# A change to a kernel

A Trainium2 kernel in Tile. Each change is traced through the code before it is run; then its result is given, and at the end why.

## The inputs

From the reference program:

~~~python
D_MODEL = 1024
BATCH = 1
SEQ = 512
DEPTH = 2
DEC_BATCH = 1
DEC_SEQ = 256
PAST_LEN = 128
GRID_W = 64
CHUNK = 128
A_WIDTH = D_MODEL // 2
A_GROUPS = 4
A_GROUP_DIM = A_WIDTH // A_GROUPS
NA_HEADS = 8
NA_HEAD_DIM = (D_MODEL - A_WIDTH) // NA_HEADS
NA_WIDTH = NA_HEADS * NA_HEAD_DIM
NA_KH_MAX = 8
NA_KW = 16
DIFF_HEADS = 8
DIFF_HEAD_DIM = D_MODEL // DIFF_HEADS // 2
DIFF_WIDTH = DIFF_HEADS * 2 * DIFF_HEAD_DIM
D_FF = 4 * D_MODEL
Q_BLOCK = 128
LN_EPS = 1e-5
DEEPNORM_ALPHA = (2 * DEPTH) ** 0.25
DEEPNORM_BETA = (8 * DEPTH) ** -0.25
kernel_name = "hybrid_gmlp_natten_diffattn_encoder"
_first_inputs = setup_inputs
_narrow_inputs = setup_inputs
~~~

The reference program's inputs, by name, type and shape:

~~~text
x_prompt: float32 [1, 512, 1024]
x_sample: float32 [1, 256, 1024]
l0_w_in: float32 [1024, 2560]
l0_w_out: float32 [1024, 1024]
l0_gate_ln_g: float32 [512]
l0_gate_ln_b: float32 [512]
l0_w_spatial: float32 [4, 128, 128]
l0_b_spatial: float32 [4, 128]
l0_na_rpb: float32 [8, 15, 31]
l0_ln1_g: float32 [1024]
l0_ln1_b: float32 [1024]
l0_w_ff1: float32 [1024, 4096]
l0_w_ff2: float32 [4096, 1024]
l0_ln2_g: float32 [1024]
l0_ln2_b: float32 [1024]
l1_w_in: float32 [1024, 3072]
l1_w_out: float32 [1024, 1024]
l1_lambda_q1: float32 [64]
l1_lambda_k1: float32 [64]
l1_lambda_q2: float32 [64]
l1_lambda_k2: float32 [64]
l1_subln_g: float32 [128]
l1_ln1_g: float32 [1024]
l1_ln1_b: float32 [1024]
l1_w_ff1: float32 [1024, 4096]
l1_w_ff2: float32 [4096, 1024]
l1_ln2_g: float32 [1024]
l1_ln2_b: float32 [1024]
~~~

## The kernel

This version passes the check below. Parts that the changes do not touch are left out, as marked.

~~~python
import math
from contextlib import ExitStack
import numpy as np
import concourse.bass as bass
import concourse.tile as tile
from concourse import mybir
from concourse.masks import make_identity
F32 = mybir.dt.float32
F32R = mybir.dt.float32r
AF = mybir.ActivationFunctionType
ALU = mybir.AluOpType
P = 128
D = 1024
NK = 8
NP, NS = 512, 256
NT = NP + NS
TT = NT // P
SPANS = [(0, 384), (384, 768)]
THIRDS = [(0, 256), (256, 512), (512, 768)]
NHEAD = 8
DH = 64
GRID_W = 64
KW = 16
RPB_R, RPB_C = 15, 31
BLK = (16, 32)
ROWS = (8, 4)
ROWLEN = (64, 128)
PAD = (17, 48)
RPB_ROWS = (15, 7)
DFF = 4096
EPS = 1e-5
ALPHA = 4.0 ** 0.25
LAM_INIT = 0.8 - 0.6 * math.exp(-0.3)
BIG = 1e30
HALVES = ((slice(0, DH), slice(DH, P)), (slice(DH, P), slice(0, DH)))
def flat(*lists):
    return [q for l in lists for q in l]
def weave(main, fill, held=0, free=0, lead=1.0, pre=0, ready=lambda fn: True):
    total_m, total_f = sum(c for c, _ in main), sum(c for c, _ in fill)
    done, i = 0.0, 0
    used = 0.0
    while used < pre and i < len(fill):
        used += fill[i][0]
        fill[i][1]()
        i += 1
    for n, (c, fn) in enumerate(main):
        fn()
        done += c
        while i < (len(fill) if n + 1 >= held else min(free, len(fill))) and used * total_m < done * total_f * lead and ready(fill[i][1]):
            used += fill[i][0]
            fill[i][1]()
            i += 1
    for _, fn in fill[i:]:
        fn()
def run(jobs):
    for _, fn in jobs:
        fn()
class Trunk:
    def __init__(self, ctx, tc, a, outs):
        self.ctx, self.tc, self.nc, self.a, self.outs = ctx, tc, tc.nc, a, outs
        nc = self.nc
        keep = ctx.enter_context(tc.tile_pool(name="keep", bufs=1))
        self.keep = keep
        self.psum = ctx.enter_context(
            tc.tile_pool(name="psum", bufs=1, space=bass.MemoryType.PSUM))
        self.small = ctx.enter_context(tc.tile_pool(name="small", bufs=1))
        self.wpool = ctx.enter_context(tc.tile_pool(name="wpool", bufs=1))
        self.xH = keep.tile([P, NK, NT], F32R, name="xh")
        self.xL = keep.tile([P, NK, NT], F32R, name="xl")
        self.nat = [keep.tile([P, D], F32, name=f"nat{t}") for t in range(TT)]
        self.ident = keep.tile([P, P], F32, name="ident")
        make_identity(nc, self.ident)
        self.eps = keep.tile([P, 1], F32, name="eps")
        nc.vector.memset(self.eps, EPS)
        self.inv = keep.tile([P, 1], F32, name="inv")
        nc.vector.memset(self.inv, -1.0 / D)
        self.half = keep.tile([P, 1], F32, name="half")
        nc.vector.memset(self.half, -0.5)
        self.n = 0
        self.ph = ""
        self.turns = []
        self.turning = self.turn
        self.hpool = ctx.enter_context(tc.tile_pool(name="hscr", bufs=1, space=bass.MemoryType.DRAM))
        self.edge = ctx.enter_context(tc.tile_pool(name="edge", bufs=1, side="right"))
        self.edge.tile([P, 8], F32, name="edge")
    def uid(self, s):
        self.n += 1
        return f"{s}{self.ph}_{self.n}"
    def bank(self, tag="ps"):
        return self.psum.tile([P, 512], F32, tag=tag, name=self.uid(tag), bufs={"ps": 3, "pa": 5}[tag])
    def stat(self, w=1):
        return self.small.tile([P, w], F32, tag=f"st{w}", name=self.uid("st"), bufs={1: 24, 2: 4, 6: 4}[w])
    def tok(self, t):
        return slice(t * P, (t + 1) * P)
    def mm3(self, ps, lh, ll, rh, rl, start, stop, more=False):
        kw = dict(skip_group_check=True) if more else {}
        mm = self.nc.tensor.matmul
        mm(ps, lh, rh, start=start, stop=False, **kw)
        mm(ps, lh, rl, start=False, stop=False, **kw)
        mm(ps, ll, rh, start=False, stop=stop, **kw)
    def split(self, src, hi, lo):
        self.nc.scalar.copy(hi, src)
        self.nc.vector.tensor_sub(lo, src, hi.bitcast(F32))
    def weights(self, src, pool=None, spare=False, parts=1):
        nc = self.nc
        raw = self.wpool.tile([P, D], F32, tag="raw", name=self.uid("raw"), bufs=3)
        if pool is None:
            hi, lo = [self.wpool.tile([P, D], F32R, tag="w", name=self.uid(n), bufs=8) for n in ("wh", "wl")]
        else:
            hi, lo = [pool.tile([P, D], F32R, tag="w2", name=self.uid(n)) for n in ("wh", "wl")]
        for i in range(parts):
            cs = slice(i * D // parts, (i + 1) * D // parts)
            nc.sync.dma_start(raw[:, cs], src[:, cs])
            nc.scalar.copy(hi[:, cs], raw[:, cs])
            (nc.gpsimd if spare else nc.vector).tensor_tensor(lo[:, cs], raw[:, cs], hi[:, cs].bitcast(F32), op=ALU.subtract)
        return hi, lo
    def proj_span(self, ws, a, b, evac, step=1):
        box = {}
        def q(k0):
            def f():
                if k0 == 0:
                    box["ps"] = self.bank()[:, :b - a]
                for k in range(k0, k0 + step):
                    wh, wl = [w[:, k * P:(k + 1) * P] for w in ws()]
                    self.mm3(box["ps"], wh, wl, self.xH[:, k, a:b], self.xL[:, k, a:b], k == 0, k == NK - 1)
                if k0 + step == NK:
                    evac(box["ps"], a, b)
            return f
        return [(1.28 * (b - a) * step, q(k)) for k in range(0, NK, step)]
    def row(self, t, vec, n=D):
        self.nc.sync.dma_start(t, bass.AP(tensor=vec.tensor, offset=vec.offset, ap=[[0, P], [1, n]]))
    def col(self, vec, name):
        t = self.keep.tile([P, 1], F32, name=name)
        self.nc.sync.dma_start(t, bass.AP(tensor=vec.tensor, offset=vec.offset, ap=[[1, P], [1, 1]]))
        return t
    def power(self, var, scale=1.0):
        ve, rs = self.stat(), self.stat()
        self.nc.vector.tensor_scalar(ve, var, scale, EPS, op0=ALU.mult, op1=ALU.add)
        self.pow = self.nc.gpsimd.tensor_tensor(rs, ve, self.half, op=ALU.pow)
        return rs
# ... lines 141 to 156 left out
    def norm(self, x, sums, junk, g, b):
        nc = self.nc
        mean, sq = self.stat(), self.stat()
        nc.vector.scalar_tensor_tensor(mean, sums[0], sums[1], self.inv, op0=ALU.add, op1=ALU.mult)
        nc.scalar.activation(junk, x, AF.Square, bias=mean, scale=1.0, accum_out=sq)
        rs = self.power(sq, 1.0 / D)
        nc.vector.scalar_tensor_tensor(x, x, mean, g, op0=ALU.add, op1=ALU.mult)
        nc.vector.scalar_tensor_tensor(x, x, rs, b, op0=ALU.mult, op1=ALU.add)
    def turn(self, t):
        nc = self.nc
        cs = self.tok(t)
        def q(i):
            def f():
                ps = self.bank("pa")
                for j in range(4):
                    k = 4 * i + j
                    nc.tensor.transpose(ps[:, j * P:(j + 1) * P], self.nat[t][:, k * P:(k + 1) * P], self.ident)
                self.split(ps.rearrange("p (k c) -> p k c", c=P),
                           self.xH[:, 4 * i:4 * i + 4, cs], self.xL[:, 4 * i:4 * i + 4, cs])
            return f
        return [(440, q(i)) for i in range(2)]
    def nat_group(self, ws, act, t, nh, first, total=None):
        nc = self.nc
        cs = slice(nh * 512, nh * 512 + 512)
        ps = self.bank()
        w = ws()
        for j in range(len(w)):
            ah, al = act(j, t)
            self.mm3(ps, ah, al, w[j][0][:, cs], w[j][1][:, cs], j == 0, j == len(w) - 1)
        x = self.nat[t][:, cs]
        if first:
# ... lines 188 to 192 left out
    def nat_quanta(self, ws, n, act, first):
        return [(656 * n, lambda t=t, nh=nh: self.nat_group(ws, act, t, nh, first))
                for t in range(TT) for nh in range(2)]
    def nat_last(self, ws, act, gb, junk, lag=2, out=False):
        nc = self.nc
        g, b = gb
        for t in range(TT):
            sums = [self.stat(), self.stat()]
            for nh in range(2):
                self.nat_group(ws, act, t, nh, False, sums[nh])
                if nh == 0 and t >= lag > 2:
                    run(self.turns.pop(0))
            self.norm(self.nat[t], sums, junk(), g, b)
# ... lines 206 to 208 left out
            else:
                self.turns.append(self.turning(t))
                if t >= lag == 2:
                    run(self.turns.pop(0))
    def load_gb(self, pool, tag, g, b):
        out = []
        for v in (g, b):
            out.append(pool.tile([P, D], F32, tag=tag, name=self.uid("gb")))
            self.row(out[-1], v)
        return out
    def after_norm(self, jobs):
        left = TT - len(self.turns)
        for i, (a, b) in enumerate(THIRDS):
            while left < 2 * i + 2:
                run(self.turns.pop(0))
                left += 1
            for ws, spans in jobs:
                run(spans(a, b))
                if self.turns:
                    run(self.turns.pop(0))
                    left += 1
    def lazy(self, fn):
        box = []
        def get():
            if not box:
                box.append(fn())
            return box[0]
        return get
    def softmax_part(self, ps, bneg, pool, width):
        nc = self.nc
        p = pool.tile([P, self.pw], F32, tag="p", name=self.uid("p"))[:, :width]
        mn, sm, r = self.stat(), self.stat(), self.stat()
        nc.vector.tensor_tensor_reduce(out=p, in0=ps, in1=bneg, scale=1.0, scalar=3e38,
                                       op0=ALU.add, op1=ALU.min, accum_out=mn)
        nc.scalar.activation(p, p, AF.Exp, bias=mn, scale=-1.0, accum_out=sm)
        nc.vector.reciprocal(r, sm)
        return p, r
    def keys(self, t):
        if t >= 4:
            return 0, 2, 4
        return (self.first[t], self.count[t], 0) if self.near else (0, 4, 0)
    def attention(self, pl, prob, values, emit):
# ... lines 251 to 254 left out
        def s(t):
            def f():
                p[t] = prob(t)
            return f
        def tr(t):
            def f():
                if "pt" not in box:
                    box["pt"] = [pl.tile([P, offs[-1]], F32R, tag="pt", name=self.uid("pt")) for _ in range(2)]
                    box["st"] = [pl.tile([P, 2, NS], F32R, tag="sp", name=self.uid("sp")) for _ in range(2)]
                k0, n, base = self.keys(t)
                hi, lo = box["pt" if t < 4 else "st"]
                ps = self.bank("pa")
                for j in range(n):
                    nc.tensor.transpose(ps[:, j * P:(j + 1) * P], p[t][:, j * P:(j + 1) * P], self.ident)
                if t >= 4 or not self.near:
                    c = self.tok(t - base)
# ... lines 271 to 275 left out
                for i, (lo_j, hi_j) in enumerate(self.runs(steps)):
                    d = steps[lo_j + 1] - steps[lo_j] if hi_j - lo_j > 1 else P
                    src = ps[:, lo_j * P:hi_j * P].rearrange("p (k c) -> p k c", c=P)
                    dst = [bass.AP(tensor=x.tensor, offset=x.offset + steps[lo_j],
                                   ap=[list(x.ap[0]), [d, hi_j - lo_j], [1, P]]) for x in (hi, lo)]
                    self.split(src, dst[0], dst[1])
            return f
        def pv(prompt):
            def f():
# ... lines 285 to 287 left out
                order = ([0, 3, 1, 2] if self.near else range(4)) if prompt else range(2)
                o = self.bank("pa")[:, :w]
                for n, i in enumerate(order):
                    a, c = (q0[i] * P, qn[i] * P) if prompt else (0, NS)
                    ph, pw = [x[:, offs[i]:offs[i] + c] if prompt else x[:, i, :] for x in (hi, lo)]
                    out, last = o[:, a:a + c], n == len(order) - 1
                    if self.near:
                        nc.tensor.matmul(out, v[:, base + i], ph, start=n == 0, stop=False)
                        nc.tensor.matmul(out, v[:, base + i], pw, start=False, stop=last)
                    else:
                        self.mm3(out, v[0][:, base + i], v[1][:, base + i], ph, pw, n == 0, last)
                emit(o, slice(0, NP) if prompt else slice(NP, NT))
            return f
        S = [(self.cost_s * (self.cost_r if t >= 4 else self.keys(t)[1] / 4) + (self.cost_x if t == 2 else 0), s(t))
             for t in range(TT)]
        T = [(self.cost_t * self.keys(t)[1], tr(t)) for t in range(TT)]
        V = [(1800 if self.near else 2600, pv(True)), (660 if self.near else 990, pv(False))]
        return S, T, V
    @staticmethod
    def runs(steps):
        out, i = [], 0
        while i < len(steps):
            j = i + 1
            while j < len(steps) and (j == i + 1 or steps[j] - steps[j - 1] == steps[i + 1] - steps[i]):
                j += 1
            out.append((i, j))
            i = j
        return out
    def qk_job(self, pool, src, scale, out, spare=False, stack=False):
        nc = self.nc
        ws = self.lazy(lambda: self.weights(src, spare=spare))
        def evac(ps, a, b):
            if "t" not in out:
                out["t"] = pool().tile([P, 2, NT], F32R, tag="h", name=self.uid("qk"))
# ... lines 322 to 340 left out
        def quanta(a, b):
            qs = self.proj_span(ws, a, b, evac)
            if stack and scale is None:
                qs[-1][1].after = 3 if a == 0 else 5
            return qs
        return ws, quanta
    def key_lows(self, pool):
        self.scored = TT
        self.kl = pool.tile([P, 2, NT], F32R, tag="kl", name=self.uid("kl"))
        for n, (_, other) in enumerate(HALVES):
            self.nc.gpsimd.memset(self.kl[other, n, :].bitcast(F32), 0.0)
    def v_job(self, pool, src, out, stack=False):
        ws = self.lazy(lambda: [self.weights(src[i]) for i in range(2)])
        def q(t, k0):
            def f():
                cs = self.tok(t)
                if "v" not in out:
                    if stack:
                        v = out["v"] = pool().tile([P, TT, 4, 2 * DH], F32R, tag="v", name=self.uid("v"))
                        out["parts"] = [v[:, :, :, s] for s in (slice(0, DH), slice(DH, 2 * DH))]
                    else:
                        out["v"] = [pool().tile([P, TT, 256], F32R, tag="v", name=self.uid("v")) for _ in range(2)]
                if k0 == 0:
                    out["ps"] = self.bank()[:, :256]
                w = ws()
                for k in range(k0, k0 + 4):
                    wh, wl = [x.rearrange("p (k c) -> p k c", c=256)[:, k % 4, :] for x in w[k // 4]]
                    self.mm3(out["ps"], self.xH[:, k, cs], self.xL[:, k, cs], wh, wl, k == 0, k == NK - 1)
                if k0 == 4:
                    if stack:
                        self.split(out["ps"].rearrange("p (h d) -> p h d", d=DH), *[v[:, t] for v in out["parts"]])
                    else:
                        self.split(out["ps"], out["v"][0][:, t, :], out["v"][1][:, t, :])
            return f
        return ws, [(1320, q(t, k0)) for t in range(TT) for k0 in (0, 4)]
    def o_job(self, src, tiles, first):
        ws = self.lazy(lambda: [self.weights(s) for s in src])
        return ws, self.nat_quanta(ws, len(src), self.act_h(tiles), first)
    def act_h(self, tiles):
        return lambda j, t: (tiles()[j][:, 0, self.tok(t)], tiles()[j][:, 1, self.tok(t)])
    def fillers(self, per_unit):
        jobs = [(u, j) for u, js in enumerate(per_unit) for j in js]
        out = [[] for _ in per_unit]
        for i, (u, (ws, quanta)) in enumerate(jobs):
            if i == 0:
                out[u].append((0, ws))
            if i + 1 < len(jobs):
                out[u].append((0, jobs[i + 1][1][0]))
            out[u] += flat(*[quanta(a, b) for a, b in SPANS]) if callable(quanta) else quanta
        return out
    def pipeline(self, mains, fills, wait, lag=2):
        carry = []
        for u, (S, T, V) in enumerate(mains):
            main = S[:lag] + carry
            held = len(main)
            for t in range(lag, TT):
                main += [S[t], T[t - lag]]
            carry = T[TT - lag:] + V
            if u == len(mains) - 1:
                main += [(wait, fn) for _, fn in T[TT - lag:]]
                carry = V
            weave(main, fills[u], held, 12, 1.08 if self.near else 1.04, (1500 if self.near else 3600) if u else 0,
                  lambda fn: self.scored >= getattr(fn, "after", 0))
        run(carry)
    def side(self, name, side, bufs):
        guard = self.tc.tile_pool(name=name, bufs=1, side=side, reuse_waits="tile")
        m = guard.__enter__()
        class Side:
            tags = set(bufs)
            def tile(s, shape, dt, tag, name):
                return m.tile(shape, dt, tag=tag, name=name, bufs=bufs[tag])
            def end(s):
                guard.__exit__(None, None, None)
        return Side()
    @staticmethod
    def both(left, right):
        class Both:
            def tile(s, shape, dt, tag, name):
                return (right if tag in right.tags else left).tile(shape, dt, tag, name)
        return Both()
    def mix0(self, ahead):
        nc, a = self.nc, self.a
        left = self.side("m0l", "left", dict(h=9))
        right = self.side("m0r", "right", dict(v=1, p=4, pt=2, sp=2, tb=1, b=1, mk=1, kl=1))
        pl = self.both(left, right)
        qs, ks, vs = [{} for _ in range(4)], [{} for _ in range(4)], [{} for _ in range(2)]
        aT, bT = [], []
        def qjob(p):
            return self.qk_job(lambda: pl, a["wf0"][4 + p], -0.125, qs[p], stack=True)
        def kjob(p):
            return self.qk_job(lambda: pl, a["wf0"][8 + p], None, ks[p], stack=True)
        def vjob(g):
            return self.v_job(lambda: pl, a["wva0"][g], vs[g], True)
        def ojob(i, n, tiles, first):
            return self.o_job([a["wo0"][i + j] for j in range(n)], tiles, first)
        us = {}
        def ujob(g):
            ws = self.lazy(lambda: self.weights(a["wf0"][g]))
            def evac(ps, c, d):
                u = us[g, c] = pl.tile([P, 512], F32, tag="p", name=self.uid("u"))[:, :d - c]
                self.gelu = nc.scalar.activation(u, ps, AF.Gelu_apprx_tanh)
            return ws, flat(self.proj_span(ws, 0, NP, evac), self.proj_span(ws, NP, NT, evac))
        def mixed(g, sample):
            base, n, nb, w = (NP, 2, 2, 64) if sample else (0, 4, 4, 32)
            if not sample:
                aT.append(pl.tile([P, 2, NT], F32R, tag="h", name=self.uid("aT")))
            at = aT[g]
            cs = slice(base, base + n * P)
            mp = self.bank("pa")[:, :n * P]
            gs = slice((4 * sample + g) * P, (4 * sample + g + 1) * P)
            for j in range(n):
                i = 4 * sample + j
                nc.tensor.matmul(mp[:, j * P:(j + 1) * P], vc[i // 3][:, i % 3, g * P:(g + 1) * P],
                                 wsb[:, gs], start=True, stop=True)
            mx = pl.tile([P, 512], F32, tag="p", name=self.uid("mx"))[:, :n * P]
            bb = bsb[:, gs].rearrange("p (b s) -> p b s", s=w)[:, :, None, :].to_broadcast([P, nb, n, w])
# ... lines 457 to 461 left out
        oA = ojob(2, 2, lambda: aT[2:4], False)
        per += [[vjob(0)], [qjob(1), kjob(1)], [ojob(0, 2, lambda: aT[:2], True)], [qjob(2), kjob(2)],
                [vjob(1)], [qjob(3), kjob(3)], [(oA[0], oA[1][:6])], [(oA[0], oA[1][6:])]]
        last = self.lazy(lambda: [self.weights(a["wo0"][4 + j], spare=True) for j in range(4)])
        fills = self.fillers(per)
        self.ph = "V"
        self.near, self.first, self.count, self.pw = True, (0, 0, 1, 2), (2, 3, 3, 2), 512
        vps = [self.bank("pa" if t < 4 else "ps") for t in range(TT)]
        for k in range(NK):
            if k == 3:
# ... lines 472 to 475 left out
            xr = pl.tile([P, NT], F32, tag="h", name=self.uid("xr"))
# ... lines 477 to 490 left out
        gates = pl.tile([P, 3, 512], F32, tag="h", name="gates")
# ... lines 492 to 494 left out
        wsb, bsb = [pl.tile([P, 1024], F32, tag="pt", name=n) for n in ("wsb", "bsb")]
        nc.sync.dma_start(wsb, a["wsp"])
        self.row(bsb, a["bsp"], 1024)
        for ws, _ in per[3]:
            ws()
        vg, vc = [[pl.tile([P, 3, 512], F32, tag="h", name=f"{n}{h}") for h in range(2)] for n in ("vg", "vc")]
        gated = self.gate_norm(vps, [vg[i // 3][:, i % 3, :] for i in range(TT)],
                               lambda: pl.tile([P, 512], F32, tag="p", name=self.uid("junk")), gg, gb)
        for i, _ in enumerate(gated):
# ... lines 504 to 508 left out
        for ws, _ in per[4]:
            ws()
        tables = self.na_masks(pl), scratch
        self.raws = [self.na_load(pl, tables, h) for h in range(1)]
        self.ph = "U"
        with self.tc.high_priority(200):
# ... lines 515 to 522 left out
        with self.tc.issue_after(self.gelu.ins):
            load = nc.scalar.add_instruction(mybir.InstLoadActFuncSet(
                name=nc.get_next_instruction_name(), engine=mybir.EngineType.Activation, act_func_set_id=6))
        with self.tc.issue_after(load.ins):
            self.constants(pl)
        fills[-1].insert(len(fills[-1]) * 2 // 3, (0, last))
        mains = []
        self.pw = 384
# ... lines 531 to 537 left out
        self.nat_last(last, self.act_h(lambda: bT), gb,
                      lambda: pl.tile([P, D], F32, tag="h", name=self.uid("junk")), 3)
        left.end()
    def na_unit(self, pl, h, qs, ks, vs, bT, tables):
        nc = self.nc
        pr, n = divmod(h, 2)
        rows = slice(n * DH, n * DH + DH)
        box, raws = {}, self.raws
        self.cost_s, self.cost_r, self.cost_x, self.cost_t = 560, 0.62, 600, 122
        def prob(t):
            if t == 0:
                self.ph = f"N{h}"
                box["bn"] = self.na_table(pl, tables, raws[h])
            if t == 3 and h + 1 < NHEAD:
                raws.append(self.na_load(pl, tables, h + 1))
            self.scored = t
            k0, c, base = self.keys(t)
            cs, keys = self.tok(t), slice((base + k0) * P, (base + k0 + c) * P)
            q, k = qs[pr]["t"], ks[pr]["t"]
            s = self.bank("pa")[:, :c * P]
            nc.tensor.matmul(s, q[:, n, cs], k[:, n, keys], start=True, stop=False)
            nc.tensor.matmul(s, q[:, n, cs], self.kl[:, n, keys], start=False, stop=True)
            p, r = self.softmax_part(s, box["bn"][t], pl, c * P)
            nc.scalar.activation(p, p, AF.Copy, scale=r)
            return p
        def values():
            return vs[pr // 2]["v"][:, :, h % 4]
        def emit(o, cs):
            if len(bT) == pr:
                bT.append(pl.tile([P, 2, NT], F32R, tag="h", name=self.uid("bT")))
            x = pl.tile([P, 512], F32, tag="p", name=self.uid("x"))[rows, :cs.stop - cs.start]
            nc.scalar.copy(x, o[HALVES[n][1]])
            nc.vector.tensor_add(x, o[rows], x)
            self.split(x, bT[pr][rows, 0, cs], bT[pr][rows, 1, cs])
        return self.attention(pl, prob, values, emit)
    def na_rows(self, pl):
        nc, a = self.nc, self.a
        dp = self.ctx.enter_context(self.tc.tile_pool(name="scr", bufs=1, space=bass.MemoryType.DRAM))
        scratch, stores = [], []
        for s in range(2):
            w, rows, rl = BLK[s], ROWS[s], ROWLEN[s]
            n = RPB_ROWS[s] * rl
            sm = pl.tile([P, n], F32, tag=("b", "h")[s], name=self.uid("rpb"))[:NHEAD, :]
# ... lines 581 to 585 left out
            base = dp.tile([NHEAD, n], F32, name=f"rpbp{s}")
            stores.append((base, sm))
            step = rows * rl + w
            scratch.append((base, dp.tile([NHEAD, P * step + w], F32, name=f"rpbs{s}"), step))
        return scratch, stores
    def na_masks(self, pl):
        nc, a = self.nc, self.a
        mk = pl.tile([P, 256], F32, tag="mk", name="mk")
        tmp = pl.tile([P, 512], F32, tag="p", name="mtmp")
        cols = self.keep.tile([P, 6], F32, name="cols")
        masks, at = {}, 0
        for s in range(2):
            w, rows, rl = BLK[s], ROWS[s], ROWLEN[s]
            cl, lo, hi = [cols[:, 3 * s + i:3 * s + i + 1] for i in range(3)]
            nc.sync.dma_start(cl, bass.AP(tensor=a["col"].tensor, offset=a["col"].offset + s * P, ap=[[1, P], [1, 1]]))
            nc.vector.tensor_scalar(lo, cl, float(w - 8), None, op0=ALU.add)
            nc.vector.tensor_scalar(hi, cl, float(w + 8), None, op0=ALU.add)
            X = tmp[:, s * 256:s * 256 + 3 * w]
            nc.gpsimd.iota(X, pattern=[[1, 3 * w]], base=0, channel_multiplier=0, allow_small_or_imprecise_dtypes=True)
            edge = tmp[:, s * 256 + 128:s * 256 + 130]
            nc.vector.tensor_scalar(edge[:, 0:1], hi, float(w + 16), None, op0=ALU.max)
# ... lines 607 to 621 left out
    def na_copies(self, scratch):
        for s in range(2):
            w, rows, rl = BLK[s], ROWS[s], ROWLEN[s]
            base, sc, step = scratch[s]
            for r in range(rows):
                self.nc.sync.dma_start(
                    bass.AP(tensor=sc.tensor, offset=sc.offset + r * w * step,
                            ap=[[P * step + w, NHEAD], [step + 1, w], [1, rows * rl]]),
                    bass.AP(tensor=base.tensor, offset=base.offset + (rows - 1 - r) * rl,
                            ap=[[RPB_ROWS[s] * rl, NHEAD], [0, w], [1, rows * rl]]))
    def na_load(self, pl, tables, h):
        raw = pl.tile([P, 768], F32, tag="tb", name=self.uid("tb"))
        for s in range(2):
            w, rows, rl = BLK[s], ROWS[s], ROWLEN[s]
            _, sc, step = tables[1][s]
            first = h * (P * step + w) + PAD[s] - 1 - (0 if s == 0 else 16)
            self.nc.sync.dma_start(
                raw[:, 384 * s:384 * s + 384].rearrange("p (i x) -> p i x", x=3 * w),
                bass.AP(tensor=sc.tensor, offset=sc.offset + first, ap=[[step, P], [rl, rows], [1, 3 * w]]))
        return raw
    def na_table(self, pl, tables, raw):
        nc = self.nc
        masks = tables[0]
        bn = pl.tile([P, 1408], F32, tag="b", name=self.uid("bn"))
        out, at = [None] * TT, 0
# ... lines 647 to 661 left out
    SEQ = ("P1", "P5", "P6", "P3", "P7", "P2", "P4")
    BANK = {"P1": "a", "P6": "a", "P7": "a", "P4": "a", "P5": "d", "P3": "d", "P2": "b"}
    def fturn(self, t, box):
# ... lines 665 to 669 left out
        def move(src, dh, dl):
            ps = self.bank("pa")
            for j in range(4):
                self.nc.tensor.transpose(ps[:, j * P:(j + 1) * P], src[:, j * P:(j + 1) * P], self.ident)
            self.split(ps.rearrange("p (k c) -> p k c", c=P), dh, dl)
        def main(i, src):
            ks = slice(4 * i, 4 * i + 4)
            move(src, self.xH[:, ks, cs], self.xL[:, ks, cs])
        def extra(i, src):
            xh, xl = box["x"]
            move(src, xh[:, i, :, c1], xl[:, i, :, c1])
        def t1():
            d = box[t] = self.wpool.tile([P, D], F32, tag="raw", name=self.uid("td"), bufs=3)
            nc.vector.tensor_sub(d[:, lo], x[:, lo], y[:, lo])
            main(0, d[:, lo])
        def t3():
            d = box[t][:, hi]
            nc.vector.tensor_sub(d, x[:, hi], x[:, lo])
            extra(1, d)
        def t2():
            d = box[t]
            nc.vector.tensor_sub(d[:, lo], x[:, hi], d[:, lo])
            extra(0, d[:, lo])
        def t4():
            d = box[t]
            nc.vector.tensor_sub(d[:, lo], y[:, hi], d[:, lo])
            extra(2, d[:, lo])
        if t < 3:
            qs = [lambda: main(0, x[:, lo]), lambda: main(1, x[:, hi])]
        else:
            qs = [t1, lambda: main(1, x[:, hi]), t3, t2, t4]
        return [(440, q) for q in qs]
    def operand(self, src, pool=None):
        if pool is None:
            w = self.wpool.tile([P, 2, 512], F32R, tag="w", name=self.uid("wh"), bufs=8)
        else:
            w = pool.tile([P, 2, 512], F32R, tag="w2", name=self.uid("wh"))
        self.split(src, w[:, 0, :], w[:, 1, :])
        return w[:, 0, :], w[:, 1, :]
    def ffn(self, layer, ahead=None):
        nc, a = self.nc, self.a
        w1, w2 = a[f"ff1_{layer}"], a[f"ff2_{layer}"]
        sub, add = ALU.subtract, ALU.add
        NPAIR, EARLY, SUPER = 16, 3, [tuple(range(8)), tuple(range(8, 14))]
        self.ph = f"F{layer}0"
        pre = self.side(f"f{layer}p", "right", dict(w2=2 * EARLY))
        box = {}
        self.turning = lambda t: self.fturn(t, box)
        ops = {}
        for p in range(EARLY):
            raw = self.wpool.tile([P, D], F32, tag="raw", name=self.uid("raw"), bufs=3)
            nc.sync.dma_start(raw, w1[2 * p])
            for i, n in enumerate(("P1", "P2")):
                ops[p, n] = self.operand(raw[:, 512 * i:512 * i + 512], pre)
        yield
        left = self.side(f"f{layer}l", "left", dict(xh=1, xl=1, rw=2, ft=5))
        tile = lambda tag, shape, dt=F32, pool=left: pool.tile(shape, dt, tag=tag, name=self.uid(tag))
        raws, F, hs, right = {}, {}, {}, []
        xh, xl = [tile(n, [P, 3, 4, 384], F32R) for n in ("xh", "xl")]
        box["x"] = xh, xl
        def load(p):
            if p < NPAIR:
                raws[p] = tile("rw", [P, 8, 512])
                nc.sync.dma_start(raws[p][:, 2:6, :].rearrange("p (j h) c -> p j (h c)", j=2),
                                  w1[2 * p:2 * p + 2].rearrange("j p c -> p j c"))
        load(1)
        load(0)
        for p in range(EARLY):
            F[p] = dict(t1=tile("ft", [P, 384]))
        hd = [self.hpool.tile([len(g), 7, P, 384], F32, name=f"hd{layer}{i}") for i, g in enumerate(SUPER + [(14, 15)])]
        one, two = slice(0, 384), slice(384, 768)
        X = {"P1": (0, one), "P2": (4, one), "P3": (4, two), "P5": (0, two), "P6": 0, "P7": 1, "P4": 2}
        order = [(p, n) for n in self.SEQ if n not in ("P1", "P2") for p in range(2)]
        order += [(2, n) for n in self.SEQ if n not in ("P1", "P2")]
        order.append((EARLY, "P1"))
        for p in range(EARLY, NPAIR):
            order += [(p, n) for n in ("P5", "P6", "P3", "P7", "P2")] + [(p + 1, "P1")] * (p + 1 < NPAIR) + [(p, "P4")]
        groups = [(p, ns) for ns in (("P5", "P6"), ("P3", "P7"), ("P4",)) for p in range(2)]
        groups += [(2, ns) for ns in (("P5", "P6"), ("P3", "P7"), ("P4",))]
        groups.append((EARLY, ("P1",)))
        for p in range(EARLY, NPAIR):
            groups += [(p, ns) for ns in (("P5", "P6"), ("P3", "P7"), ("P2", "P4"))] + [(p + 1, ("P1",))] * (p + 1 < NPAIR)
        HAVE = {("P1",): 2, ("P5", "P6"): slice(0, 7, 6), ("P3", "P7"): slice(1, 8, 6), ("P2", "P4"): slice(3, 6, 2), ("P4",): 5}
        used, at = [0], [0]
        def summed(p):
            r = raws[p]
            nc.vector.tensor_tensor(r[:, 0], r[:, 4], r[:, 5], op=add)
            nc.vector.tensor_tensor(r[:, 6:8], r[:, 0:4:2], r[:, 2:6:2], op=sub)
            nc.vector.tensor_tensor(r[:, 1], r[:, 3], r[:, 6], op=sub)
        def prepare(upto=len(groups)):
            while at[0] < upto:
                p, ns = groups[at[0]]
                if used[0] + len(ns) > 8:
                    return
                at[0] += 1
                used[0] += len(ns)
                r = raws[p]
                if ns[0] == "P5" and p > 1:
                    summed(p)
                if len(ns) == 1:
                    ops[p, ns[0]] = self.operand(r[:, HAVE[ns]])
                else:
                    h, l = [self.wpool.tile([P, 2, 512], F32R, tag="w", name=self.uid(n), bufs=8) for n in ("wh", "wl")]
                    self.split(r[:, HAVE[ns]], h, l)
                    for i, n in enumerate(ns):
                        ops[p, n] = h[:, i], l[:, i]
                if ns[-1] == "P4" and p:
                    for q in (2, 3) if p == 1 else (p + 2,):
                        load(q)
        left_of = {}
        def product(p, n, pre=False):
# ... lines 781 to 784 left out
            if not more:
                f[b] = self.bank("ps" if b == "a" else "pa")[:, :384]
            ps = f[b]
            for k in range(4):
# ... lines 789 to 794 left out
            if not pre:
                g = next(ns for q, ns in groups if q == p and n in ns)
                left_of[p, g] = left_of.get((p, g), len(g)) - 1
                if left_of[p, g] == 0:
                    used[0] -= len(g)
            evacuate(p, n, ps)
        def squared(p, x, src, dst):
            nc.scalar.activation(x, src, AF.Relu)
            nc.scalar.activation(dst, x, AF.Square)
        def first(p):
            f = F[p]
            if p not in hs:
                hs[p] = tile("hs", [P, 8, 384], pool=right[0])
            squared(p, f["t1"], f["t1"], hs[p][:, 0 if p >= 14 else 4])
            if "s1" in f:
                third(p)
        def third(p):
            h = hs[p]
            if p < 14:
                nc.vector.tensor_tensor(h[:, 2:4], h[:, 1:5:3], h[:, 4:8:3], op=sub)
        def evacuate(p, n, ps):
# ... lines 816 to 835 left out
                    nc.vector.tensor_tensor(h[:, 6], h[:, 5], h[:, 2], op=sub)
                del F[p]
                return
            nc.vector.tensor_tensor(ct, ps, f["u2" if n == "P3" else "t5"], op=add)
            squared(p, ct, ct, h[:, {"P3": 1, "P7": 3}[n] if plain else {"P3": 7, "P7": 0}[n]])
            if n == "P7" and not plain:
                nc.vector.tensor_tensor(h[:, 1], h[:, 7], h[:, 0], op=add)
                f["s1"] = True
                if p < EARLY:
                    third(p)
        def store(p):
            s = 0 if p < 8 else 1 if p < 14 else 2
            n = 7 if p < 14 else 4
            nc.sync.dma_start(hd[s][p - (0, 8, 14)[s], :n].rearrange("o p c -> p o c"), hs[p][:, :n])
        turns = self.turns
        self.turns = []
        T = {t: [fn for _, fn in q] for t, q in zip((3, 4, 5), turns)}
        summed(0)
        for q in ("P1 0", "P1 1", "3 0", "P1 2", "4 0", "P2 0", "P2 1", "3 3", "P2 2", "5 0"):
            x, i = q.split()
            if x[0] == "P":
                product(int(i), x, True)
            else:
                T[int(x)][int(i)]()
            if q == "3 0":
                prepare(1)
                summed(1)
            elif q == "P2 1":
                prepare(2)
        pre.end()
        right.append(self.side(f"f{layer}r", "right", dict(hs=2, ct=2)))
        for p in range(2):
            first(p)
        for i, (p, n) in enumerate(order):
            self.ph = f"F{layer}{p}"
            if (p, n) == (2, "P5"):
                store(0)
                store(1)
            elif n == "P7" and p > 2:
                store(p - 1)
            product(p, n)
            if p == 2 and n == "P3":
                first(2)
            for t, j in {0: ((4, 3), (5, 3)), 1: ((3, 1), (4, 1), (5, 1)), 2: ((3, 2), (4, 2), (5, 2)),
                         3: ((3, 4), (4, 4), (5, 4))}.get(i, ()):
                T[t][j]()
            if i:
                prepare()
            if p == NPAIR - 2 and n == "P1":
                heads = self.heads(layer, w2)
        self.ph = f"G{layer}0"
        yield from self.second(layer, left, right[0], SUPER, hd, w2, ahead, lambda: store(NPAIR - 1), heads)
    def quarter(self, t, w2, p, i, j):
        first = w2[2 * p + i]
        self.nc.sync.dma_start(t, bass.AP(tensor=first.tensor, offset=first.offset + 512 * j,
                                          ap=[[D, P], [2 * P * D, 2], [1, 512]]))
        return t
    def heads(self, layer, w2):
        self.ph = f"G{layer}0"
        return [self.quarter(self.wpool.tile([P, 2, 512], F32, tag="raw", name=self.uid("raw"), bufs=3), w2, 2 * c, 0, 0)
                for c in range(3)]
    def second(self, layer, left, right, SUPER, hd, w2, ahead, store, heads):
# ... lines 898 to 901 left out
        tile = lambda tag, shape, dt=F32, pool=left: pool.tile(shape, dt, tag=tag, name=self.uid(tag))
        W = [P, 2, 512]
        X = {(0, c): t for c, t in enumerate(heads)}
        Y, Z, V = {}, {}, {}
        SLOT = {"P1": 4, "P5": 1, "P6": 2, "P3": 6, "P7": 3, "P2": 5, "P4": 0}
        units = [(s, n, c) for s in range(len(SUPER)) for n in self.SEQ for c in range(len(SUPER[s]) // 2)]
        n1, n2 = slice(0, 512), slice(512, D)
        hin, ops, banks = {}, {}, {}
        def weight(s, n, c):
            p = SUPER[s][2 * c]
            if n == "P1" and (s, c) not in X:
                X[s, c] = self.quarter(tile("gx", W), w2, p, 0, 0)
            elif n == "P5":
                Y[s, c] = self.quarter(tile("gy", W), w2, p, 0, 1)
            elif n == "P6":
                Z[s, c] = self.quarter(tile("gz", W, pool=right), w2, p, 1, 1)
            elif n == "P2":
                V[s, c] = self.quarter(tile("gz", W, pool=right), w2, p, 1, 0)
        def hidden(s, n, c):
            hin[s, n, c] = tile("hi", [P, 2, 384])
            nc.sync.dma_start(hin[s, n, c], hd[s][2 * c:2 * c + 2, SLOT[n]].rearrange("j p c -> p j c"))
        def fetch(i):
            if i < len(units):
                weight(*units[i])
                hidden(*units[i])
        def halves(x):
            q = tile("hq", [P, 2, 768], F32R)
            self.split(x.rearrange("p j c -> p (j c)"), q[:, 0], q[:, 1])
            return q
        def prepare(i):
            if i >= len(units):
                return
            s, n, c = k = units[i]
            x, y, z = X[s, c], Y.get((s, c)), Z.get((s, c))
            src = x
            if n == "P5":
                nc.vector.tensor_tensor(x, y, x, op=sub)
            elif n == "P6":
                nc.vector.tensor_tensor(x, z, x, op=sub)
            elif n == "P3":
                src = z
            elif n == "P7":
                nc.vector.tensor_tensor(y, z, y, op=sub)
                src = y
            elif n == "P2":
                src = V[s, c]
            elif n == "P4":
                nc.vector.tensor_tensor(x, V[s, c], x, op=sub)
            w = [self.wpool.tile(W, F32R, tag="w", name=self.uid(v), bufs=8) for v in ("wh", "wl")]
            self.split(src, *w)
            ops[k] = w, halves(hin.pop(k))
        def product(i):
# ... lines 954 to 956 left out
            more = n in ("P6", "P7", "P4", "P3")
            end = c == len(SUPER[s]) // 2 - 1
            for t in range(3):
                if c == 0 and not more:
                    banks[b, t] = self.bank("ps" if b == "a" else "pa")
                ps = banks[b, t]
                for j in range(2):
# ... lines 964 to 974 left out
        def heavy(j, pool, tag):
            raw = self.wpool.tile([P, D], F32, tag="raw", name=self.uid("raw"), bufs=3)
            nc.sync.dma_start(raw, w2[28 + j])
            hi, lo = [tile(tag, [P, D], F32R, pool=pool) for _ in range(2)]
            self.split(raw, hi, lo)
            return hi, lo
# ... lines 981 to 989 left out
        LEAD, AHEAD = 3, 6
# ... lines 991 to 998 left out
        for i, (s, n, c) in enumerate(units):
# ... lines 1000 to 1002 left out
            product(i)
            if s == len(SUPER) - 1 and c == 0 and n in ("P2", "P4"):
                self.ph = f"G{layer}7"
                for j in range(2):
                    ws.append(heavy(len(ws), *((left, "gy") if n == "P2" else (right, "gz"))))
        self.ph = f"G{layer}7"
        for j in range(4):
# ... lines 1010 to 1012 left out
        def act(j, t):
            return [hq[j][:, i, self.tok(t)] for i in range(2)]
# ... lines 1015 to 1018 left out
        self.nat_last(lambda: ws, act, gb, lambda: right.tile([P, D], F32, tag="gb", name=self.uid("junk")), 2, ahead is None)
# ... lines 1020 to 1022 left out
    def mix1(self, ahead):
# ... lines 1024 to 1027 left out
        def unit(h):
            self.cost_s, self.cost_r, self.cost_x, self.cost_t = 1300, 0.68, 0, 176
            def prob(t):
# ... lines 1031 to 1040 left out
                q, k = qs[h]["t"], ks[h]["t"]
                ps = [self.bank("pa")[:, :w] for _ in range(2)]
                for n in range(2):
                    nc.tensor.matmul(ps[n], q[:, n, cs], k[:, n, keys], start=True, stop=False)
                    nc.tensor.matmul(ps[n], q[:, n, cs], self.kl[:, n, keys], start=False, stop=True)
                pp = [self.softmax_part(s, al[:, c0:c0 + w], pl, w) for s in ps]
                (p1, r1), (p2, r2) = pp
# ... lines 1048 to 1052 left out
            def values():
                return [v[:, :, (h % 2) * P:(h % 2) * P + P] for v in vs[h // 2]["v"]]
            def emit(o, cs):
                if len(aT) == h:
                    aT.append(pl.tile([P, 2, NT], F32R, tag="h", name=self.uid("aT")))
                out = aT[h]
                w = cs.stop - cs.start
                sq = pl.tile([P, 512], F32, tag="p", name=self.uid("sq"))[:, :w]
                nc.scalar.activation(sq, o, AF.Square)
                def rms():
                    ms = self.bank("pa")[:, :w]
                    nc.tensor.matmul(ms, ones, sq, start=True, stop=True)
                    nc.scalar.activation(sq, ms, AF.Ln, bias=self.eps, scale=1.0)
                    nc.scalar.activation(sq, sq, AF.Exp, scale=-0.5)
                    nc.vector.tensor_mul(sq, o, sq)
                    nc.scalar.activation(out[:, 0, cs], sq, AF.Copy, scale=gcol)
                    nc.vector.scalar_tensor_tensor(out[:, 1, cs], sq, gcol, out[:, 0, cs].bitcast(F32),
                                                   op0=ALU.mult, op1=ALU.subtract)
                pend.append(rms)
            return self.attention(pl, prob, values, emit)
        def qjob(h):
            return self.qk_job(lambda: pl, a["wf1"][h], -0.125, qs[h], h > 1, True)
        def kjob(h):
            return self.qk_job(lambda: pl, a["wf1"][8 + h], None, ks[h], h > 1, True)
        def vjob(g):
            return self.v_job(lambda: pl, a["wva1"][g], vs[g])
        def ojob(g):
            return self.o_job([a["wo1"][2 * g + j] for j in range(2)], lambda: aT[2 * g:2 * g + 2], g == 0)
# ... lines 1081 to 1093 left out
        fills = self.fillers(per)
        last = self.lazy(lambda: [self.weights(a["wo1"][4 + j], spare=True) for j in range(4)])
        fills[-1].insert(len(fills[-1]) * 2 // 3, (0, last))
        self.ph = "D"
        for ws, _ in lead:
# ... lines 1099 to 1102 left out
        pl = self.both(left, right)
        lam, ones, gcol = self.lam, self.ones, self.gcol
        self.near, self.pw = False, 512
        self.key_lows(pl)
        al = pl.tile([P, 1280], F32, tag="tb", name="al")
        parts = [(al[:, :896], 0, [[16, 7], [64, 8], [1, 16]], -48), (al[:, 896:], 1, [[32, 3], [64, 4], [1, 32]], -32)]
        for part, s, pattern, base in parts:
            pos = self.stat()
            nc.sync.dma_start(pos, bass.AP(tensor=a["pos"].tensor, offset=a["pos"].offset + s * P, ap=[[1, P], [1, 1]]))
            nc.vector.tensor_scalar(pos, pos, -1.0, None, op0=ALU.mult)
            nc.gpsimd.iota(part, pattern=pattern, base=base, channel_multiplier=0, allow_small_or_imprecise_dtypes=True)
            nc.scalar.activation(part, part, AF.Abs, bias=pos, scale=1.0)
        self.after_norm(lead)
        self.pipeline([unit(h) for h in range(8)], fills, 2535)
        while pend:
            pend.pop(0)()
        right.end()
        ahead()
        self.ph = "O1"
        gb = self.load_gb(pl, "h", a["ln11_g"], a["ln11_b"])
        self.nat_last(last, self.act_h(lambda: aT[4:]), gb,
                      lambda: pl.tile([P, D], F32, tag="h", name=self.uid("junk")), 3)
        left.end()
        yield
    def constants(self, pl):
        nc, a = self.nc, self.a
        es = []
        for i in (1, 2):
            x, y = [pl.tile([P, 512], F32, tag="p", name=self.uid("lv"))[:, :DH] for _ in range(2)]
            self.row(x, a[f"lq{i}"], DH)
            self.row(y, a[f"lk{i}"], DH)
            nc.vector.tensor_mul(x, x, y)
            s, e = self.stat(), self.stat()
            nc.vector.reduce_sum(s, x, axis=mybir.AxisListType.X)
            nc.scalar.activation(e, s, AF.Exp)
            es.append(e)
        self.lam = self.keep.tile([P, 1], F32, name="lam")
        nc.vector.tensor_sub(self.lam, es[0], es[1])
        nc.vector.tensor_scalar(self.lam, self.lam, LAM_INIT, None, op0=ALU.add)
        self.ones = self.keep.tile([P, P], F32, name="ones")
        nc.vector.memset(self.ones, 1.0 / P)
        self.gcol = self.col(a["subln_g"], "gcol")
        nc.vector.tensor_scalar(self.gcol, self.gcol, 1.0 - LAM_INIT, None, op0=ALU.mult)
def trunk(tc, a, outs):
    with ExitStack() as ctx:
        t = Trunk(ctx, tc, a, outs)
        with tc.manual_schedule(engines={mybir.EngineType.PE, mybir.EngineType.SP}):
            f1 = t.ffn(1)
            m1 = t.mix1(lambda: next(f1))
            f0 = t.ffn(0, lambda: next(m1))
            t.mix0(lambda: next(f0))
            next(f0)
            next(m1)
            next(f1)
def blocks(x, s):
    return np.ascontiguousarray(np.swapaxes(x.reshape(-1, GRID_W // BLK[s], BLK[s], *x.shape[1:]), 0, 1)).reshape(x.shape)
def unblock(x, s):
    return np.swapaxes(x.reshape(GRID_W // BLK[s], -1, BLK[s], *x.shape[1:]), 0, 1).reshape(x.shape)
def host_layout(i):
    c = np.ascontiguousarray
    def ftiles(w):
        k, n = w.shape
        return c(w.reshape(NK, P, n // P, P).transpose(2, 1, 0, 3).reshape(n // P, P, NK * P))
    def vtiles(w):
        n = w.shape[1]
        return c(w.reshape(2, 4, P, n // 256, 256).transpose(3, 0, 2, 1, 4).reshape(n // 256, 2, P, 1024))
    def ktiles(w):
        return c(w.reshape(w.shape[0] // P, P, w.shape[1]))
    i = {k: np.asarray(v) for k, v in i.items()}
    x = np.concatenate([blocks(i[f"x_{n}"][0], s) for s, n in enumerate(("prompt", "sample"))], axis=0)
# ... lines 1173 to 1202 left out
def kernel(**inputs):
# ... lines 1204 to 1207 left out
    for name, v in host_layout(inputs).items():
        arrays[f"in_{name}_dram"] = v
        args[name] = nc.dram_tensor(f"in_{name}_dram", v.shape, mybir.dt.from_np(v.dtype), kind="ExternalInput").ap()
    outs = [nc.dram_tensor(f"out_{i}_dram", (n, D), F32, kind="ExternalOutput").ap() for i, n in enumerate((NP, NS))]
# ... lines 1212 to 1217 left out
~~~

## The check

Each version is built for the chip and then run in the instruction-level simulator with its race detector on. The run must end, and the outputs must be finite and agree with the reference within bounds. A version can fail by a data race, a semaphore race, a deadlock, NaN or inf, wrong values, a read of memory that it has not written, or a refusal by the build. The simulator fills memory that was never written with NaN and refuses most reads of bytes that still belong to an earlier tile. Tile gives a tile its slot at its first write; tiles of one tag take their slots in the order in which the code first writes them, while other ready work may be reordered; a deadlock over slots is found when the kernel is built.

## Change 1, to the kernel above

~~~diff
--- before.py
+++ after.py
@@ -391,10 +391,12 @@
     def pipeline(self, mains, fills, wait, lag=2):
         carry = []
         for u, (S, T, V) in enumerate(mains):
-            main = S[:lag] + carry
-            held = len(main)
+            main = S[:lag] + carry[:-1]
             for t in range(lag, TT):
                 main += [S[t], T[t - lag]]
+                if t == lag:
+                    main += carry[-1:]
+                    held = len(main)
             carry = T[TT - lag:] + V
             if u == len(mains) - 1:
                 main += [(wait, fn) for _, fn in T[TT - lag:]]
~~~

### Trace

1. The diff has one hunk, in `pipeline`.
   - `main` now starts with `S[:lag] + carry[:-1]`, which drops the previous unit's sample `pv(False)` from the head.
   - `carry[-1:]` is appended after `S[2], T[0]`.
   - `held` is taken at that point.
   - No shape or pool changes. The order moves for PSUM tags `ps` and `pa`, and for SBUF tags `p`, `pt`, `sp`, `v` and `kl`, among others.

2. The new order by hand.
   - Unit 0: `carry` is empty, so main is S0 S1 S2 T0 and `held` goes from 2 to 4.
   - A middle unit: previously S0 S1 T4' T5' Vp' Vs' with `held` 6. Now S0 S1 T4' T5' Vp' S2 T0 Vs' with `held` 8.
   - Last unit: the head is the same; T4, T5 are appended and V runs at the end as before.
   - Both slices are legal on an empty list, and `held` is always set because `lag` < TT.

3. Does T0 overwrite what Vs' still reads? `tr(0)` makes new `pt` and `st` tiles, but `hi, lo = box["pt" if t < 4 else "st"]` selects `pt`. The old `pt` pair is read by Vp', which precedes T0. The new `st` pair belongs to T4, after Vs', so the two `sp` slots are free in time. Lines 271 to 275 are left out. On the printed lines this closes.

4. Does tag `p` (4 slots in mix0) run short? S0 and S1 hold two beside p4', p5'. T4', T5' free two; Vp' uses one for `x` and releases it after its split. S2 makes three live, T0 drops to two, and Vs' takes one for `x`. The peak is four, which closes. In mix1 the lines that pop `pend` are left out, so nothing is concluded there.

5. Is `kl` overwritten early? The `after` values 3 and 5 sit on the last quantum of each K span. At most 12 fill entries may run before `held`, and a K job follows 16 Q quanta. That closes for mix0.

6. Which fills now run before Vs'? `per` ends with eight lists for the eight heads, `[vjob(1)]` fifth, so it fills unit 4 (the slice in lines 531 to 537 is left out; the lists pair with heads as `fills[-1]` does). Head 3 uses `vs[pr // 2]` = `vs[0]`, so Vs' of unit 3, now later in unit 4, reads the old V tile. The pool has `v=1`. `vjob(1)` creates its tile under that tag and first writes it in the split at t = 0, k0 = 4. That split must await Vs' of unit 3.

7. How many V quanta precede Vs'? Each costs 1320, twelve in all: total_f = 15840.
   - S costs: 280, 420, 1020, 280, 347.2, 347.2 = 2694.4.
   - T costs: 244, 366, 366, 244, 244, 244 = 1708.
   - V: 1800 + 660 = 2460.
   - total_m = 6862.4. With lead 1.08 the factor is 2.493.

   Old order: after Vp' done = 280 + 420 + 244 + 244 + 1800 = 2988, limit 7449. Five quanta give 6600, so a sixth runs (7920) and it stops. Six quanta are t = 0, 1, 2, filling exactly the three `ps` banks, then Vs' runs and frees V.

8. New order: S2 raises done to 4008, limit 9992. 7920 and 9240 are below it, so quanta seven and eight run (10560). T0 raises done to 4252, limit about 10600, so a ninth runs. Nine quanta plus the zero-cost weight entry make ten, under `free` = 12, and `ready` passes as these functions have no `after`.

9. Can quantum seven start on PE? It is t = 3, k0 = 0, and takes a fourth `self.bank()` with `ps` bufs 3. The nearest bank is released only after the t = 0 split has read it. That split writes the new V tile, whose only slot is held until Vs' of unit 3 has read `vs[0]`. Vs' is later in PE's order, and `manual_schedule` lists PE. The Trainium skill's TensorE page says matmuls start and complete in program order, so the hardware does not bring Vs' forward either. The cycle is: fourth `ps` bank → split → `v` slot → Vs' → PE behind the fourth bank. Neither split of t = 1 nor t = 2 escapes, since both write the same new tile.

10. Weighing. Steps 3 to 5 close on printed lines. The cycle in step 9 does not depend on timing: it follows from the three `ps` banks, the one `v` slot and the fixed PE order. Slots are resolved at build, so the forecast is a deadlock found while the kernel is built, ahead of any value or memory check.

Verdict before the run: it deadlocks (chance of passing: 4 in 100).

### Result

The version deadlocked.

~~~text
DeadlockException: Deadlock detected!
Tile vN3_375_2054 (needed by I-2080, InstTensorCopy from kernel.py::102) is waiting for a slot of tag 'v' of pool 'm0r' (bufs=1); all of that tag's slots are held by vN0_146_1012.
Tile bnN5_432_2371 (needed by I-2372, InstTensorTensor from kernel.py::657) is waiting for a slot of tag 'b' of pool 'm0r' (bufs=1); all of that tag's slots are held by bnN4_377_2082.
Tile tbN5_469_2534 (needed by I-2535, InstDMACopy from kernel.py::640) is waiting for a slot of tag 'tb' of pool 'm0r' (bufs=1); all of that tag's slots are held by tbN4_408_2272.
Tile whN5_463_2501 (needed by I-2504, InstTensorCopy from kernel.py::114) is waiting for a slot of tag 'w' of pool 'wpool' (bufs=8); all of that tag's slots are held by whN3_345_1921, whN3_348_1927, whN3_373_2049, whN4_429_2353, wlN3_346_1922, wlN3_349_1928, wlN3_374_2050, wlN4_430_2354.
Tile psN4_399_2199 (needed by I-2200, InstMatmult from kernel.py::98) is waiting for a slot of tag 'ps' of pool 'psum' (bufs=3); all of that tag's slots are held by psN3_376_2055, psN4_390_2120, psN4_393_2161.
If the tiles on a line above must be live at the same time, raise bufs= for their tag or give some of them another tag.
  line 1214, in kernel: with tile.TileContext(nc) as tc:
~~~

## Trying a fix

Step 9 found it: psN4_399_2199 is the fourth `ps` bank, vN3_375_2054 the new V tile, vN0_146_1012 the tile that the delayed `pv(False)` reads. A repair must stop V quanta at six before `held`; `free` bounds them for both mixers without moving `pv(False)` back.

~~~diff
--- before.py
+++ after.py
@@ -402,5 +402,5 @@
                 main += [(wait, fn) for _, fn in T[TT - lag:]]
                 carry = V
-            weave(main, fills[u], held, 12, 1.08 if self.near else 1.04, (1500 if self.near else 3600) if u else 0,
+            weave(main, fills[u], held, 7, 1.08 if self.near else 1.04, (1500 if self.near else 3600) if u else 0,
                   lambda fn: self.scored >= getattr(fn, "after", 0))
         run(carry)
~~~

Seven entries are one zero-cost weight entry and six V quanta, so three `ps` banks suffice until `pv(False)` releases the old V tile; later quanta follow it. Other fills are only delayed and catch up at `held`, before S3. In `mix1` the same cap holds, but the left-out handling of `pend` could hide a second fault with `p` tiles or `pa` banks once `pv(False)` comes after S2. That is the main risk. Chance of passing: 64 in 100.

The patched version passed the check.

The run confirms in the simulator, though not on a chip, that the cap cures the deadlock with `pv(False)` still behind `S[2], T[0]`, and that no second fault from `pend` follows. The cap is wider than the fault: in units with other jobs too, up to five fill entries that `free` = 12 allowed now wait for `held`. The run does not show whether `mix1`, whose job lists are left out, needed the cap. Nor does `free` bound every entry there: the first loop of `weave` looks only at `pre`, and with `pre` = 3600, where a list starts with a `qk_job`, it runs eight quanta of 491.52, which is more than seven entries. Stopping at six is also not the only repair: a second slot of `v`, if SBUF has room for it, would let the split of t = 0 run and free its bank.

## Why change 1 failed

The rule, from the check's text and `manual_schedule`: a tag's slot is given at first write, and the PE runs in written order. So PE work that is placed ahead of a slot's last reader, and whose evacuations write into that slot, must fit in the banks free without that slot.

Before the change only the cost balance in `weave` kept this: it stopped at six quanta, which three `ps` banks hold. The bound `free` = 12 was too loose to protect anything here.

On a chip. The build stops while the instructions are being ordered, so no program exists and nothing reaches a chip.

The trace in hindsight. The forecast before the first run was right, and step 9 decided it. Recounting gives 2694.4 + 1708 + 2460 = 6862.4 and limits of about 7449, 9992 and 10600, so six quanta before the change and nine after. Steps 3 and 4 rested partly on left-out lines, and step 6 on pairing the lists with heads across a left-out slice; the result bears that pairing out. Step 7 does not mention the two `pre` quanta, but `used` counts them, so its totals hold. The patched version keeps the new place of `pv(False)` and passes, which agrees with the count of six as what three banks can carry.

To carry over. When a change delays, in a fixed PE order, the last reader of a tile whose slot the next tile of its tag needs, count the filler quanta that now run before it: if they need more PSUM banks than can be held while their evacuations wait for that slot, the build deadlocks.
